# A change to a kernel

A Trainium2 kernel in raw Bass. Each change is traced through the code before it is run; then its result is given, and at the end why.

## The inputs

From the reference program:

~~~python
D_MODEL = 1024
BATCH = 1
SEQ = 1024
DEPTH = 1
EPS = 1e-6
NEG_INF = -1e30
A_HEADS = 8
A_HEAD_DIM = 64
A_WIDTH = A_HEADS * A_HEAD_DIM
DILATED_PATTERNS = ((128, 1), (512, 4), (2048, 16))
A_BLOCK = 64
REL_BUCKETS = 32
REL_MAX_DISTANCE = 1024
B_HEADS = 8
B_Q_LORA = 256
B_KV_LORA = 128
B_QK_NOPE = 64
B_QK_ROPE = 32
B_V_DIM = 64
B_WIDTH = B_HEADS * B_V_DIM
ROPE_THETA = 10000.0
B_Q_BLOCK = 128
MIX_WIDTH = A_WIDTH + B_WIDTH
IN_PROJ_WIDTH = 3 * A_WIDTH + B_Q_LORA + B_KV_LORA + B_QK_ROPE
N_GROUPS = 4
EXPERTS_PER_GROUP = 8
N_EXPERTS = N_GROUPS * EXPERTS_PER_GROUP
TOP_K_IN_GROUP = 2
EXPERT_FF = 256
MOE_BLOCK = 128
GRID_W = 64
HEAD_DIM = 128
LA_HEADS = 8
LA_DIM = LA_HEADS * HEAD_DIM
CONV_K = 5
CHUNK = 64
ATT_HEADS = 8
KV_HEADS = 2
GQA_GROUP = ATT_HEADS // KV_HEADS
ATT_Q_DIM = ATT_HEADS * HEAD_DIM
ATT_KV_DIM = KV_HEADS * HEAD_DIM
Q_BLOCK = 128
MEM_TOKENS = 256
MEM_HEADS = 4
MEM_HEAD_DIM = D_MODEL // MEM_HEADS
_drawn_inputs = setup_inputs
def setup_inputs(seed=0):
    out = dict(first_inputs(seed))
    for name, value in second_inputs(seed + 1).items():
        if name != "x":
            out[name + "_2"] = value
    return out
def setup_inputs(seed=0):
    import zlib
    import numpy as np
    out = dict(_drawn_inputs(seed))
    spreads = {}
    factors = {'g_out_a': 2.722,
     'b_router_group': 5.368,
     'b_router_expert': 7.312,
     'la_norm_w_2': 4.455,
     'q_norm_w_2': 8.0,
     'k_norm_w_2': 8.0,
     'b_gate_2': 8.0,
     'mix_post_norm_2': 3.63,
     'mem_pre_norm_2': 4.589,
     'mem_kv_norm_2': 2.867,
     'mem_post_norm_2': 13.056,
     'ffn_pre_norm_2': 11.03,
     'ffn_post_norm_2': 22.835}
    for name, (base, spread) in spreads.items():
        noise = np.random.default_rng([zlib.crc32(name.encode()), seed]).standard_normal(out[name].shape)
        drawn = base * np.exp(spread * noise) if base else spread * noise
        out[name] = __import__('jax').numpy.asarray(drawn.astype(out[name].dtype))
    for name, factor in factors.items():
        out[name] = (out[name] * factor).astype(out[name].dtype)
    return out
~~~

## The kernel

This version passes the check below. Parts that the changes do not touch are left out, as marked.

~~~python
from contextlib import ExitStack, contextmanager
import numpy as np
import concourse.bass as bass
from concourse import mybir
F32 = mybir.dt.float32
F32R = mybir.dt.float32r
I32 = mybir.dt.int32
U32 = mybir.dt.uint32
ALU = mybir.AluOpType
ACT = mybir.ActivationFunctionType
AX = mybir.AxisListType
P = 128
# ... lines 13 to 37 left out
        before = self.n
# ... lines 39 to 44 left out
class Stage:
    used = []
    def __init__(self, nc, name):
        self.nc, self.name, self.ctx, self.sems, self.pool_sems = nc, name, ExitStack(), [], 0
        self.place = {}
# ... lines 50 to 59 left out
    def sb(self, name, shape, dt=F32):
        tensor = self.ctx.enter_context(self.nc.sbuf_tensor(f"{self.name}_{name}", list(shape), dt))
        self.place[name] = self.nc.sbuf_base - 4 * int(np.prod(shape[1:]))
        return tensor
    def over(self, name, shape, dt, under, skip):
        return self.nc.alloc_sbuf_tensor_at(f"{self.name}_{name}", list(shape), dt, offset=self.place[under] + 4 * skip)
# ... lines 66 to 80 left out
def attend_heads(nc, name, ident_dram, heads):
    NT = T // P
# ... lines 83 to 103 left out
    with Stage(nc, name) as st:
# ... lines 105 to 131 left out
        with nc.Block() as block:
# ... lines 133 to 187 left out
            def _(pe):
                def score(n):
                    j, t = divmod(n, NT)
# ... lines 191 to 233 left out
                def turn_back(m):
                    j, i = divmod(m, GROUP // 2)
# ... lines 236 to 257 left out
            def _(act):
# ... lines 259 to 268 left out
                for n in range(U + 5):
# ... lines 270 to 275 left out
                    if 2 <= n < U + 2:
                        i = n - 2
                        m, u = divmod(i, 2)
# ... lines 279 to 284 left out
                    if n < U:
                        j, t = divmod(n, NT)
# ... lines 287 to 299 left out
            def _(dve):
# ... lines 301 to 310 left out
                for n in range(U + 6):
                    if n < U:
                        j, t = divmod(n, NT)
# ... lines 314 to 329 left out
                    if 2 <= n < U + 2:
                        i = n - 2
                        m, u = divmod(i, 2)
# ... lines 333 to 337 left out
                    if n >= GROUP + 5 and (n - 5) % GROUP == 0:
                        w = (n - 5) // GROUP - 1
                        j, t = divmod(w * GROUP, NT)
# ... lines 341 to 415 left out
def out_layers(nc, name, a, ident_dram, mixed, x1, xrows, logits, blank):
    NT, KC = T // P, D // P
# ... lines 418 to 420 left out
    with Stage(nc, name) as st:
# ... lines 422 to 425 left out
        x_new, x_n = st.sb("x_new", [P, 3, D]), st.sb("x_n", [P, 2, D])
# ... lines 427 to 438 left out
        w_in = st.sems_of("w_in", 2)
        mix_in, x_in, x_stored = st.sems_of("mix_in", 3), st.sems_of("x_in", 3), st.sems_of("x_stored", 3)
        n_stored = st.sems_of("n_stored", 2)
        w_hi_set, w_split, r_scaled, r_hi_set, r_split = (st.sem(s) for s in ("w_hi_set", "w_split", "r_scaled", "r_hi_set", "r_split"))
# ... lines 443 to 448 left out
        with nc.Block() as block:
            @block.sync
            def _(sp):
# ... lines 452 to 455 left out
                def load_x(t):
# ... lines 457 to 459 left out
                    sp.dma_start(x_new[:, t % 3], a["x"][t * P:(t + 1) * P, :]).then_inc(x_in[t % 3], 16)
                def load_piece(q):
                    if q >= 2:
                        sp.wait_ge(w_split, 2 * (q - 1))
                    src = a["w_out"][2 * q * P:(2 * q + 2) * P, :].rearrange("(k p) n -> p k n", p=P)
                    sp.dma_start(w_raw[:, q % 2], src).then_inc(w_in[q % 2], 16)
# ... lines 466 to 482 left out
                for t in range(NT):
# ... lines 484 to 486 left out
                    sp.dma_start(x1[t * P:(t + 1) * P, :], x_new[:, t % 3]).then_inc(x_stored[t % 3], 16)
# ... lines 488 to 500 left out
            def _(dve):
# ... lines 502 to 509 left out
                def low_weights(q):
                    dve.wait_ge(w_hi_set, 2 * (q + 1))
                    for i in range(2):
                        k = 2 * q + i
                        dve.scalar_tensor_tensor(out=w_lo[:, k], in0=w_raw[:, q % 2, i], scalar=gcol[:, k:k + 1], in1=w_hi[:, k].bitcast(F32),
                                                 op0=ALU.mult, op1=ALU.subtract).then_inc(w_split, 1)
# ... lines 516 to 520 left out
                def add_x(t):
                    dve.wait_ge(x_in[t % 3], 16 * (t // 3 + 1))
                    dve.wait_ge(mm_done, t + 1)
                    for h in range(2):
                        half = slice(h * BANK, (h + 1) * BANK)
                        dve.tensor_tensor(x_new[:, t % 3, half], x_new[:, t % 3, half], ps[:, h], ALU.add).then_inc(x_added, 1)
# ... lines 527 to 559 left out
            def _(act):
# ... lines 561 to 580 left out
                def high_weights(q):
                    act.wait_ge(w_in[q % 2], 16 * (q // 2 + 1))
# ... lines 583 to 585 left out
                def norm_x(t):
# ... lines 587 to 590 left out
                    act.activation(scratch[:], x_new[:, t % 3], ACT.Square, accum_out=xstat[:, 0, t:t + 1]).then_inc(x_squared, 1)
                    act.wait_ge(x_squared, t + 1)
                    act.activation(xstat[:, 1, t:t + 1], xstat[:, 0, t:t + 1], ACT.Sqrt, bias=eps[:, 0:1], scale=1.0 / D).then_inc(x_rooted, 1)
                def scale_x(t):
# ... lines 595 to 598 left out
                    act.activation(x_n[:, t % 2], x_new[:, t % 3], ACT.Copy, scale=xstat[:, 2, t:t + 1]).then_inc(x_scaled, 1)
# ... lines 600 to 635 left out
            def _(pe):
# ... lines 637 to 643 left out
                def group(t):
# ... lines 645 to 647 left out
                    for k in range(KC):
                        if t == 0:
                            pe.wait_ge(w_split, k + 1)
# ... lines 651 to 692 left out
def mixture(nc, name, ident_dram, logits, b_g, b_e, rows_dram, earlier_dram, token_ids, xn_rows, gain, kept, w_gate_up, w_down, out_rows):
    NE, NG, OV = N_EXPERTS, N_GROUPS, OVERFLOW
    NT, EG = T // P, NE // NG
# ... lines 696 to 700 left out
    with Stage(nc, name) as st:
# ... lines 702 to 714 left out
        before = st.sb("before", [P, NT + 1, NE])
# ... lines 716 to 742 left out
        x_hi, x_lo, w_hi_set, w_split = (st.sem(s) for s in ("x_hi", "x_lo", "w_hi_set", "w_split"))
# ... lines 744 to 753 left out
        with nc.Block() as block:
            @block.sync
            def _(sp):
                def load_gate_up(n, e):
                    if n >= GR:
                        sp.wait_ge(w_split, KC * (n - GR + 1))
# ... lines 760 to 805 left out
            def _(dve):
# ... lines 807 to 821 left out
                def low_weights(n, ks):
                    if n >= 2:
                        dve.wait_ge(gu_done, n - 1)
                    for k in ks:
                        dve.wait_ge(w_hi_set, KC * n + k + 1)
                        dve.scalar_tensor_tensor(out=w_lo[:, n % 2, k], in0=wgu[:, n % GR, k], scalar=gcol[:, k:k + 1], in1=w_hi[:, n % 2, k].bitcast(F32),
                                                 op0=ALU.mult, op1=ALU.subtract).then_inc(w_split, 1)
# ... lines 829 to 1017 left out
            def _(pe):
# ... lines 1019 to 1025 left out
                def gate_up(n):
# ... lines 1027 to 1029 left out
                    for k in range(KC):
                        pe.wait_ge(w_split, KC * n + k + 1)
# ... lines 1032 to 1114 left out
def delta(nc, name, ident_dram, masks_dram, levels_dram, qkvT, zs, norm_w, g_rows, vectors, out, H, rows_in, row_weights, cos, sin, rows_out):
    T = qkvT.shape[1]
    NT, D = T // P, P
# ... lines 1118 to 1125 left out
    with Stage(nc, name) as st:
# ... lines 1127 to 1141 left out
        S, vn = st.sb("S", [P, 2, P]), st.sb("vn", [P, 2, P])
# ... lines 1143 to 1215 left out
        with nc.Block() as block:
# ... lines 1217 to 1385 left out
            def _(dve):
# ... lines 1387 to 1478 left out
                def row_step(m):
                    r, k = divmod(m, 5)
# ... lines 1481 to 1494 left out
                    elif k == 2:
# ... lines 1496 to 1502 left out
                    elif k == 3:
# ... lines 1504 to 1522 left out
                for w in range(H):
                    for i in range(BATCHES):
# ... lines 1525 to 1527 left out
                        if w and i < SCANS:
                            scan_react(w - 1, *divmod(i, 2))
# ... lines 1530 to 1540 left out
                        elif i < ROW_STEPS:
# ... lines 1542 to 1549 left out
            def _(act):
# ... lines 1551 to 1615 left out
                for w in range(H):
                    for i in range(BATCHES):
# ... lines 1618 to 1622 left out
                        elif phase == HALF:
# ... lines 1624 to 1639 left out
                        elif i % 5 == 1:
# ... lines 1641 to 1659 left out
            def _(pe):
                def gram(h, j):
# ... lines 1662 to 1667 left out
                    elif j >= 2:
# ... lines 1669 to 1674 left out
                def turn_values(h, j):
# ... lines 1676 to 1678 left out
                    elif j < 2:
# ... lines 1680 to 1689 left out
                def batch(w, lev, phase, b):
# ... lines 1691 to 1701 left out
                    elif phase == HALF:
# ... lines 1703 to 1756 left out
                for w in range(H):
                    for i in range(BATCHES):
                        batch(w, *level_of(i))
                        if w and i < SCANS:
                            scan(w - 1, *divmod(i, 2))
# ... lines 1762 to 1782 left out
D = 1024
# ... lines 1784 to 1794 left out
FF = 2816
FRONT_PLAN = ("l", "v", "q", "k")
def front_layers(nc, name, a, ident_dram, v_rows, qkT, lat_v, lat_qkT, bias_rows, skew):
    NT, KC = T // P, D // P
# ... lines 1799 to 1806 left out
    CHUNKS = len(FRONT_PLAN)
# ... lines 1808 to 1815 left out
    with Stage(nc, name) as st:
# ... lines 1817 to 1847 left out
        x_in, w_in = st.sems_of("x_in", 3), st.sems_of("w_in", 2)
        rooted, inverted, xn_set, turned, x_hi, x_lo = (st.sem(s) for s in ("rooted", "inverted", "xn_set", "turned", "x_hi", "x_lo"))
        squared, w_hi_set, w_split, mm_done = (st.sem(s) for s in ("squared", "w_hi_set", "w_split", "mm_done"))
# ... lines 1851 to 1862 left out
        with nc.Block() as block:
            @block.sync
            def _(sp):
# ... lines 1866 to 1869 left out
                def load_piece(n):
                    c, q = divmod(n, PIECES)
# ... lines 1872 to 1874 left out
                    else:
                        sp.wait_ge(w_split, 2 * (n - 1))
                    src = a["w_in"][2 * q * P:(2 * q + 2) * P, at:at + wid].rearrange("(k p) n -> p k n", p=P)
                    sp.dma_start(w_raw[:, n % 2, :, 0:wid], src).then_inc(w_in[n % 2], 16)
# ... lines 1879 to 1882 left out
                def store_group(G):
                    R = G - NT
                    c, g = divmod(G, NT)
# ... lines 1886 to 1888 left out
                    else:
                        j, h = divmod(g, 2)
                        dst = qkT[starts[FRONT_PLAN[c]] + j * P:starts[FRONT_PLAN[c]] + (j + 1) * P, h * BANK:(h + 1) * BANK]
                    sp.dma_start(dst, y[:, R % 2]).then_inc(y_stored[R % 2], 16)
                def store_heads(n):
                    t, b = divmod(n, BATCH)
# ... lines 1895 to 1900 left out
                def table_step(m):
                    h, out = divmod(m, 2)
# ... lines 1903 to 1937 left out
                for p in range(POSITIONS + 3):
                    G = NT + p
                    c, g = divmod(G, NT)
# ... lines 1941 to 1965 left out
            def _(dve):
# ... lines 1967 to 1976 left out
                def low_weights(n):
                    c, q = divmod(n, PIECES)
                    wid = columns(c)[1]
                    dve.wait_ge(w_hi_set, 2 * (n + 1))
                    for i in range(2):
                        k = 2 * q + i
                        dve.scalar_tensor_tensor(out=w_lo[:, c % 2, k, 0:wid], in0=w_raw[:, n % 2, i, 0:wid], scalar=gcol[:, k:k + 1],
                                                 in1=w_hi[:, c % 2, k, 0:wid].bitcast(F32), op0=ALU.mult, op1=ALU.subtract).then_inc(w_split, 1)
# ... lines 1985 to 2053 left out
                for p in range(POSITIONS + 3):
                    G = NT + p
                    c, g = divmod(G, NT)
# ... lines 2057 to 2069 left out
            def _(act):
# ... lines 2071 to 2080 left out
                def high_weights(n):
                    c, q = divmod(n, PIECES)
                    wid = columns(c)[1]
                    act.wait_ge(w_in[n % 2], 16 * (n // 2 + 1))
# ... lines 2085 to 2150 left out
                for p in range(POSITIONS + 3):
                    G = NT + p
                    c, g = divmod(G, NT)
# ... lines 2154 to 2166 left out
            def _(pe):
# ... lines 2168 to 2174 left out
                def half_group(G, half):
                    c, g = divmod(G, NT)
                    kind, wid = FRONT_PLAN[c], columns(c)[1]
                    if half == 0:
# ... lines 2179 to 2182 left out
                        elif G < NT + 2 and G - 2 < NT:
# ... lines 2184 to 2186 left out
                    for k in range(half * KC // 2, (half + 1) * KC // 2):
                        if g == 0 and k % 2 == 0:
                            pe.wait_ge(w_split, 2 * (PIECES * c + k // 2 + 1))
                        for part, (xx, ww) in enumerate(((xT_hi, w_hi), (xT_hi, w_lo), (xT_lo, w_hi))):
# ... lines 2191 to 2193 left out
                            else:
                                j, h = divmod(g, 2)
# ... lines 2196 to 2227 left out
                def turn_heads(n):
                    t, b = divmod(n, BATCH)
# ... lines 2230 to 2275 left out
def middle_layers(nc, name, a, ident_dram, x1, expert_rows, kept, x2, qkvT, z, rest, masks_dram, g_rows, vectors):
    NT, KC = T // P, D // P
# ... lines 2278 to 2282 left out
    CHUNKS = len(MID_PLAN)
# ... lines 2284 to 2290 left out
        kind = MID_PLAN[c]
# ... lines 2292 to 2297 left out
    with Stage(nc, name) as st:
# ... lines 2299 to 2320 left out
        gain_in, const_in, wide_in, ready, w_scaled, w_hi_set, w_split = (st.sem(s) for s in ("gain_in", "const_in", "wide_in", "ready", "w_scaled", "w_hi_set", "w_split"))
        w_in, bank_out = st.sems_of("w_in", 4), st.sems_of("bank_out", 4)
# ... lines 2323 to 2325 left out
        with_a, with_b, root1_set, r1_set, x_new, root2_set, r2_set, xn_set = (
            st.sem(s) for s in ("with_a", "with_b", "root1_set", "r1_set", "x_new", "root2_set", "r2_set", "xn_set"))
# ... lines 2328 to 2353 left out
        with nc.Block() as block:
            @block.sync
            def _(sp):
                def load_piece(piece):
                    c, q = divmod(piece, 4)
                    at, wid = columns(c)
                    if c:
                        sp.wait_ge(w_split, piece - 3)
                    src = w_all[2 * q * P:(2 * q + 2) * P, at:at + wid].rearrange("(k p) n -> p k n", p=P)
                    sp.dma_start(w_raw[:, 2 * q:2 * q + 2, 0:wid], src).then_inc(w_in[q], 16)
# ... lines 2364 to 2426 left out
            def _(pool):
# ... lines 2428 to 2433 left out
                def low_weights(piece):
                    c, q = divmod(piece, 4)
                    wid = columns(c)[1]
                    pool.wait_ge(w_hi_set, piece + 1)
                    pool.tensor_tensor(w_lo[:, c % 2, 2 * q:2 * q + 2, 0:wid], w_raw[:, 2 * q:2 * q + 2, 0:wid],
                                       w_hi[:, c % 2, 2 * q:2 * q + 2, 0:wid].bitcast(F32), ALU.subtract).then_inc(w_split, 1)
# ... lines 2440 to 2470 left out
            def _(dve):
# ... lines 2472 to 2479 left out
                def new_x(t):
# ... lines 2481 to 2485 left out
                    dve.scalar_tensor_tensor(out=xs(t), in0=xs(t), scalar=stat[:, 2, t:t + 1], in1=wide[:], op0=ALU.mult, op1=ALU.mult).then_inc(x_new, 1)
# ... lines 2487 to 2524 left out
                def gate_step(step):
# ... lines 2526 to 2532 left out
                    elif step == 1:
# ... lines 2534 to 2539 left out
                    elif step == 2:
# ... lines 2541 to 2577 left out
                for c, kind in enumerate(MID_PLAN):
                    if c == 0:
                        continue
                    for g in range(sizes[c]):
# ... lines 2582 to 2585 left out
                        elif kind == "ab":
# ... lines 2587 to 2590 left out
                        elif g % 2:
# ... lines 2592 to 2597 left out
            def _(act):
                ch = Chain(act, act_steps)
                def high_weights(piece):
                    c, q = divmod(piece, 4)
                    wid = columns(c)[1]
                    act.wait_ge(w_in[q], 16 * (c + 1))
# ... lines 2604 to 2616 left out
                def second_root(t):
                    act.wait_ge(x_new, t + 1)
# ... lines 2619 to 2726 left out
            def _(pe):
# ... lines 2728 to 2746 left out
                def group(c, g):
# ... lines 2748 to 2752 left out
                    for k in range(KC):
                        if g == 0 and k % 2 == 0:
                            pe.wait_ge(w_split, 4 * c + k // 2 + 1)
                        for part, (xx, ww) in enumerate(((xT_hi, w_hi), (xT_hi, w_lo), (xT_lo, w_hi))):
# ... lines 2757 to 2759 left out
                            elif kind[0] in "zt":
# ... lines 2761 to 2794 left out
TAIL_PLAN = (("mk", 2, 4), ("mv", 2, 2), ("outa", 2, 8), ("outb", 2, 8), ("out2", 2, 8), ("mq", 2, 8), ("mo", 2, 8), ("ffu", 1, 8))
SSQ0, SSQ1, BIAS1, ROOT1, R1, SSQ2, ROOT2, R2 = range(8)
def closing_layers(nc, name, a, ident_dram, x2, o_a, o_b, gate_in, out):
    NT, KC = T // P, D // P
    KB = FF // P
    STEPS = 2 * KB
    WINO = FF // (2 * P) - 1
# ... lines 2802 to 2804 left out
    CHUNKS, GROUPS = len(plan), first[-1]
    SPLIT = 4 * CHUNKS
    DOWN = SPLIT + 7 * WINO
# ... lines 2808 to 2832 left out
    def loads_of(piece):
        c, q = divmod(piece, 4)
        return 16 * (c + 1) if c < CHUNKS - 1 else 16 * (CHUNKS + 1)
    def quarter_in(m):
        return 16 * (CHUNKS + 2 + m)
    def down_in(i):
        return 16 * (CHUNKS + 2 + WINO + i // 4)
    with Stage(nc, name) as st:
# ... lines 2841 to 2871 left out
        quarter = lambda q: w_raw[:, 2 * q:2 * q + 2].rearrange("p a (b n) -> p (a b) n", n=2 * P)
        sum_raw = scratch[:].rearrange("p a b -> p (a b)")[:, 0:2 * BANK].rearrange("p (k n) -> p k n", n=2 * P)
        factor = (quarter(0), quarter(1), quarter(0), quarter(2), quarter(3), sum_raw, quarter(1))
# ... lines 2875 to 2888 left out
        const_in, eps_set, w_hi_set, w_split = (st.sem(s) for s in ("const_in", "eps_set", "w_hi_set", "w_split"))
        w_in, bank_out, x_in, x_stored, gate_sem, ya_in = (st.sems_of(s, 4) for s in ("w_in", "bank_out", "x_in", "x_stored", "gate_in", "ya_in"))
# ... lines 2891 to 2894 left out
        ssq0_set, bias1_set, root1_set, x_new, root2_set, xn_set = (st.sem(s) for s in ("ssq0_set", "bias1_set", "root1_set", "x_new", "root2_set", "xn_set"))
# ... lines 2896 to 2901 left out
        x_diff, x_sum, w_sum, p1_kept, sum_kept, gate_set, silu_set, up_set, hid_set = (
            st.sem(s) for s in ("x_diff", "x_sum", "w_sum", "p1_kept", "sum_kept", "gate_set", "silu_set", "up_set", "hid_set"))
# ... lines 2904 to 2912 left out
        def all_read(eng, s, i):
            m, place = divmod(s, 7)
            eng.wait_ge((p1_kept, gate_set, sum_kept, sum_kept, hid_set, up_set, gate_set)[place],
                        (2, 4, 6, 6, 4, 4, 4)[place] * m + (0, 0, 0, 2, 0, 2, 2)[place] + i + 1)
# ... lines 2917 to 2923 left out
        with nc.Block() as block:
            @block.sync
            def _(sp):
                def load_piece(piece):
                    c, q = divmod(piece, 4)
                    if piece >= 4:
                        sp.wait_ge(w_split, piece - 3)
                    kind, n, _ = plan[c]
                    w = a[{"mk": "w_mkv_2", "mv": "w_mkv_2", "outa": "w_out_a_2", "outb": "w_out_b_2", "out2": "w_out_2", "mq": "w_mq_2",
                           "mo": "w_mo_2", "ffu": "w_ffn_in_2"}[kind]]
                    at, wid = (n * BANK + (D if kind == "mv" else 0), BANK) if kind != "ffu" else (n * BANK // 2, BANK // 2)
                    for j in range(BANK // wid):
                        src = w[2 * q * P:(2 * q + 2) * P, at + j * FF:at + j * FF + wid].rearrange("(k p) n -> p k n", p=P)
                        sp.dma_start(w_raw[:, 2 * q:2 * q + 2, j * wid:(j + 1) * wid], src).then_inc(w_in[q], 16)
                def load_quarter(m, q):
                    if m == 0:
                        sp.wait_ge(w_split, SPLIT - 3 + q)
                    else:
                        sp.wait_ge(w_split, SPLIT + 7 * (m - 1) + (7, 7, 4, 6)[q])
                    at = q // 2 * FF + (m + 1) * 2 * P
                    src = a["w_ffn_in_2"][q % 2 * BANK:(q % 2 + 1) * BANK, at:at + 2 * P].rearrange("(k p) n -> p k n", p=P)
                    sp.dma_start(quarter(q), src).then_inc(w_in[q], 16)
                def load_down(i):
                    q, k = i % 4, i % KB
                    if i < 4:
                        sp.wait_ge(w_split, SPLIT + 7 * (WINO - 1) + (7, 7, 4, 6)[q])
                    else:
                        sp.wait_ge(w_split, DOWN + i - 3)
                    sp.dma_start(w_raw[:, 2 * q:2 * q + 2].rearrange("p a b -> p (a b)"), a["w_ffn_out_2"][k * P:(k + 1) * P, :]).then_inc(w_in[q], 16)
# ... lines 2953 to 2966 left out
                def load_hidden(i):
# ... lines 2968 to 2970 left out
                    else:
                        product_over(sp, 7 * (WINO - 1) + 2)
# ... lines 2973 to 2988 left out
                for c, (kind, n, groups) in enumerate(plan):
                    for g in range(groups):
# ... lines 2991 to 3046 left out
                        for q in pieces_of(kind, g):
                            if c + 2 < CHUNKS:
                                load_piece(4 * (c + 2) + q)
                            elif c + 2 == CHUNKS:
                                load_quarter(0, q)
                        if kind == "ffu" and g % 4 >= 2:
# ... lines 3053 to 3056 left out
                for m in range(WINO):
                    for q in (2, 3, 0, 1):
                        if m + 1 < WINO:
                            load_quarter(m + 1, q)
                    if m + 1 == WINO:
                        for i in (2, 3, 0, 1):
                            load_down(i)
                        for u in range(4):
                            sp.wait_ge(x_stored[u], 64)
                        for i in range(8):
                            load_hidden(i)
                        for i in range(4, 8):
                            load_down(i)
                    for half in range(2):
                        for i in range(2):
                            sp.wait_ge(hid_set, 4 * m + 2 * half + i + 1)
                            slot = hidden_row(m, half, i)
                            sp.dma_start(hidT[(2 * m + 2 + i) * P:(2 * m + 3 + i) * P, half * BANK:(half + 1) * BANK], rows[:, slot]).then_inc(hid_stored[slot], 16)
                product_over(sp, 7 * (WINO - 1) + 5)
                for t in range(4):
                    sp.dma_start(xn[:, t], x4[t * P:(t + 1) * P, :]).then_inc(x4_in[t], 16)
                sp.wait_ge(hid_set, 4 * WINO)
                load_gains("ffn_post_norm_2")
                for i in range(8, STEPS):
                    load_down(i)
                    load_hidden(i)
                    if STEPS - 6 <= i < STEPS - 2:
                        t = i - (STEPS - 6)
                        sp.wait_ge(out_set, t + 1)
                        sp.dma_start(out[t * P:(t + 1) * P, :], xn[:, t]).then_inc(out_stored[t], 16)
                for t in range(4):
                    sp.wait_ge(out_stored[t], 16)
                    sp.dma_start(xn[:, t], x4[(4 + t) * P:(5 + t) * P, :]).then_inc(x4_in[t], 16)
                for t in range(4):
                    sp.wait_ge(out_set, 4 + t + 1)
                    sp.dma_start(out[(4 + t) * P:(5 + t) * P, :], xn[:, t]).then_inc(out_stored[t], 16)
                for t in range(4):
                    sp.wait_ge(out_stored[t], 32)
            @block.gpsimd
            def _(pool):
                pool.memset(eps[:], EPS).then_inc(eps_set, 1)
                def low_weights(piece):
                    q = piece % 4
                    pool.wait_ge(w_hi_set, piece + 1)
                    pool.tensor_tensor(halves(w_lo, piece), w_raw[:, 2 * q:2 * q + 2], halves(w_hi, piece).bitcast(F32), ALU.subtract).then_inc(w_split, 1)
# ... lines 3102 to 3107 stand in the diff
                def add_bias(k):
                    b = k // 8
                    pool.wait_ge(bias_in[b % 2], 16 * (b // 2 + 1))
                    pool.wait_ge(gate_sem[k % 4], 16 * (k // 4 + 1))
                    pool.tensor_tensor(gate_slot(k % 4), gate_slot(k % 4), scratch[:, b % 2], ALU.add).then_inc(biased, 1)
                for piece in range(4):
                    low_weights(piece)
                for c, (kind, n, groups) in enumerate(plan):
                    for g in range(groups):
                        if (kind, n, g) == ("mv", 1, 1):
                            add_bias(0)
                            add_bias(1)
                        if kind in ("outa", "outb") and first[c] + g - GATED0 + 2 < 32:
                            add_bias(first[c] + g - GATED0 + 2)
                        for q in pieces_of(kind, g):
# ... lines 3123 to 3129 stand in the diff
                for u in range(4):
                    pool.wait_ge(x_stored[u], 64)
# ... lines 3132 to 3138 stand in the diff
            def _(dve):
                ch = Chain(dve, dve_steps)
                def low_x(tau):
                    at = column_of(tau)
                    dve.wait_ge(x_hi, tau + 1)
                    dve.tensor_tensor(xT_lo[:, :, at:at + P], tp[:, tau % 2], xT_hi[:, :, at:at + P].bitcast(F32), ALU.subtract).then_inc(x_lo, 1)
                def normed_x(e, src, dst, gain):
                    dve.wait_ge(root2_set, e + 1)
                    ch.link(dve.reciprocal(stat[:, R2, e:e + 1], stat[:, ROOT2, e:e + 1]))
                    dve.scalar_tensor_tensor(out=dst, in0=src, scalar=stat[:, R2, e:e + 1], in1=gain, op0=ALU.mult, op1=ALU.mult).then_inc(xn_set, 1)
                def residual(layer, t, G):
                    e = 2 + NT * layer + t
                    dve.wait_ge(root1_set, e - 1)
                    ch.link(dve.reciprocal(stat[:, R1, e:e + 1], stat[:, ROOT1, e:e + 1]))
                    r = stat[:, R1, e:e + 1]
                    dve.scalar_tensor_tensor(out=scratch[:, t % 2], in0=ps[:, 4 + G % 4], scalar=r, in1=gains[:, 0, BANK:], op0=ALU.mult,
                                             op1=ALU.mult).then_inc(bank_out[G % 4], 1)
                    ch.add(dve.scalar_tensor_tensor(out=rows[:, t], in0=rows[:, t], scalar=r, in1=gains[:, 0, 0:BANK], op0=ALU.mult, op1=ALU.mult))
                    taken(dve, G)
                    dve.wait_ge(x_in[t % 4], 16 * (2 * layer + t // 4 + 1))
                    dve.tensor_tensor(ring[:, t % 4, BANK:], ring[:, t % 4, BANK:], scratch[:, t % 2], ALU.add)
                    ch.wait()
                    dve.tensor_tensor(ring[:, t % 4, 0:BANK], ring[:, t % 4, 0:BANK], rows[:, t], ALU.add).then_inc(x_new, 1)
                def final(t):
                    e = 2 + 2 * NT + t
                    u = t % 4
                    y = rows[:, 2 * u:2 * u + 2].rearrange("p a b -> p (a b)")
                    dve.wait_ge(y_root, t + 1)
                    ch.link(dve.reciprocal(stat[:, R1, e:e + 1], stat[:, ROOT1, e:e + 1]))
                    ch.link(dve.scalar_tensor_tensor(out=y, in0=y, scalar=stat[:, R1, e:e + 1], in1=gains[:, 0], op0=ALU.mult, op1=ALU.mult))
                    dve.wait_ge(x4_in[u], 16 * (t // 4 + 1))
                    dve.tensor_tensor(xn[:, u], xn[:, u], y, ALU.add).then_inc(out_set, 1)
                def keep_right(t):
                    u = t % 4
                    dve.wait_ge(y_done, t + 1)
                    if t < 4:
                        for slot in (2 * u, 2 * u + 1):
                            dve.wait_ge(hid_stored[slot], 16 * (6 if slot < 4 else 5))
                    dve.tensor_copy(rows[:, 2 * u + 1], ps[:, 2 * u + 1]).then_inc(y_right, 1)
                def low_hidden(i):
                    dve.wait_ge(hid_hi, i + 1)
                    dve.tensor_tensor(xT_lo[:, i % 8, 0:BANK], ring[:].rearrange("p a (b n) -> p (a b) n", n=BANK)[:, i % 8],
                                      xT_hi[:, i % 8, 0:BANK].bitcast(F32), ALU.subtract).then_inc(hid_lo, 1)
                def attend():
                    scale = MEM_DIM ** -0.5
                    def low_o(b):
                        qb, h = divmod(b, MEM_HEADS)
                        for dh in range(2):
                            dst = (slice(None), 2 * h + dh, slice(qb * BANK, (qb + 1) * BANK))
                            dve.wait_ge(o_hi, 2 * b + dh + 1)
                            dve.tensor_tensor(xT_lo[dst], ps[:, b % 2 * 2 + dh], xT_hi[dst].bitcast(F32), ALU.subtract).then_inc(o_lo, 1)
                    for n in range(UNITS + 1):
                        if n < UNITS:
                            u = n % 4
                            dve.wait_ge(scored, n + 1)
                            ch.link(dve.tensor_reduce(soft[:, 0, u:u + 1], s_ps(n), AX.X, ALU.max))
                            if n >= 4:
                                dve.wait_ge(exped, n - 3)
                            dve.tensor_scalar(soft[:, 1, u:u + 1], soft[:, 0, u:u + 1], -scale, None, ALU.mult).then_inc(topped, 1)
                        if n:
                            u = (n - 1) % 4
                            dve.wait_ge(exped, n)
                            ch.link(dve.reciprocal(soft[:, 3, u:u + 1], soft[:, 2, u:u + 1]))
                            dve.tensor_scalar(p_[:, u], p_[:, u], soft[:, 3, u:u + 1], None, ALU.mult).then_inc(normed, 1)
# ... lines 3203 to 3227 stand in the diff
                    for u in range(4):
                        dve.wait_ge(x_stored[u], 64)
                    dve.wait_ge(x_lo, TURNS)
                    dve.wait_ge(xn_set, 2 + 2 * NT)
                    ch.link(dve.tensor_tensor(t1_raw, f32(r12[0]), f32(r11[0]), ALU.subtract))
                    dve.wait_ge(x_diff, 1)
                    ch.link(dve.tensor_tensor(t1_raw, t1_raw, t2_raw, ALU.add))
                    ch.link(dve.tensor_tensor(t2_raw, f32(r22[0]), t1_raw, ALU.subtract))
                    dve.tensor_tensor(t2_raw, t2_raw, f32(r22[1]), ALU.add).then_inc(x_sum, 1)
                    dve.wait_ge(x_sum, 1)
                    ch.link(dve.tensor_tensor(t4_raw, f32(r21[0]), t2_raw, ALU.subtract))
                    low_sum(t2, 1, t2_raw)
                def x_sums_last():
                    dve.wait_ge(x_diff, 2)
                    ch.link(dve.tensor_tensor(t3_raw[:], f32(r22[0]), f32(r12[0]), ALU.subtract))
                    dve.tensor_tensor(t3_raw[:], t3_raw[:], t3_rest[:], ALU.add).then_inc(x_sum, 1)
                    dve.tensor_tensor(t4_raw, t4_raw, f32(r21[1]), ALU.add).then_inc(x_sum, 1)
                    low_sum(t3, 2, t3_raw[:])
                    low_sum(t4, 3, t4_raw)
                    low_sum(t1, 4, t1_raw)
                def low_sum(t, count, raw):
                    dve.wait_ge(x_hi, TURNS + count)
                    dve.tensor_tensor(t[1], raw, t[0].bitcast(F32), ALU.subtract).then_inc(x_lo, 1)
                def gate_first(m):
                    for i in range(2):
                        slot = hidden_row(m, 0, i)
                        if m:
                            dve.wait_ge(hid_stored[slot], 16 * ((m + 1) // 2))
                        dve.wait_ge(p1_kept, 2 * m + i + 1)
                        product_over(dve, 7 * m + 1, i)
                        dve.tensor_tensor(rows[:, slot], bank_of(7 * m + 1, i), first_kept(i), ALU.add).then_inc(gate_set, 1)
                def sums_second(m):
                    for i in range(2):
                        dve.wait_ge(p1_kept, 2 * m + i + 1)
                        if m:
                            dve.wait_ge(gate_set, 4 * (m - 1) + 2 + i + 1)
                        product_over(dve, 7 * m + 2, i)
                        dve.tensor_tensor(second_kept(i), bank_of(7 * m + 2, i), first_kept(i), ALU.add).then_inc(sum_kept, 1)
                def sums_third(m):
                    for i in range(2):
                        dve.wait_ge(sum_kept, 6 * m + i + 1)
# ... lines 3269 to 3310 left out
                for c, (kind, n, groups) in enumerate(plan):
# ... lines 3312 to 3315 left out
                    for g in range(groups):
                        G = first[c] + g
                        bank = ps[:, 4 + G % 4]
                        if kind == "mk":
                            dve.wait_ge(mm_done, G + 1)
                            dve.tensor_copy(kT[:, 4 * n + g], bank[:, 0:MEM]).then_inc(bank_out[G % 4], 1)
                        elif kind == "mv":
                            dve.wait_ge(mm_done, G + 1)
                            dve.tensor_copy(vv[:, g, n * BANK:(n + 1) * BANK], bank).then_inc(bank_out[G % 4], 1)
                        elif kind in ("outa", "outb"):
                            k = G - GATED0
                            dst = rows[:, g] if (kind, n) != ("outb", 1) else mixed_slot(g % 4)
                            if (kind, n) != ("outa", 0) and (kind, n) != ("outb", 1):
                                dve.wait_ge(ya_stored[g], 16 if kind == "outa" else 32)
                            if (kind, n) == ("outb", 1):
                                dve.wait_ge(turned, BOTH if g < 4 else BOTH + g - 3)
                            dve.wait_ge(sig, k + 1)
                            dve.wait_ge(mm_done, G + 1)
                            dve.tensor_tensor(dst, bank, gate_slot(k % 4), ALU.mult).then_inc(bank_out[G % 4], 1)
                            if kind == "outb":
                                dve.wait_ge(ya_in[k % 4], 16 * ((k - 16) // 4 + 1))
                                taken(dve, G)
                                dve.tensor_tensor(dst, dst, ya_slot(k % 4), ALU.add).then_inc(both_set, 1)
                        elif kind in ("out2", "mo") and n == 0:
                            e = 2 + NT * (kind == "mo") + g
                            dve.wait_ge(ssq0_set, e - 1)
                            dve.tensor_scalar(stat[:, BIAS1, e:e + 1], stat[:, SSQ0, e:e + 1], 1.0 / D, EPS, ALU.mult, ALU.add).then_inc(bias1_set, 1)
                        elif kind in ("out2", "mo"):
                            residual(int(kind == "mo"), g, G)
                        if kind in ("mq", "ffu") and n == 0 and g == 0:
                            layer = int(kind == "ffu")
                            normed_x(2 + NT * layer + 7, ring[:, 3], xn[:, 3], gains[:, 1])
                        if kind == "mq" and g % 2 == 0:
                            j, h = g % 4, g // 4
                            if n == 0:
                                dve.wait_ge(x_new, 2 * j + h + 1)
                            else:
                                dve.wait_ge(turned, X4N)
                            dve.wait_ge(mm_done, G + 1)
                            dve.tensor_copy(query(4 * n + j, h), bank).then_inc(bank_out[G % 4], 1)
                        for tau in turns_after(kind, n, g):
                            low_x(tau)
# ... lines 3358 to 3366 stand in the diff
                            slot = g // 4 * 2 + g % 4 - 2
                            taken(dve, G - 2)
                            dve.wait_ge(mm_done, G + 1)
                            dve.tensor_tensor(rows[:, slot], rows[:, slot], bank, ALU.mult).then_inc(bank_out[G % 4], 1)
                    if (kind, n) == ("mq", 1):
                        attend()
                x_sums_last()
# ... lines 3374 to 3386 stand in the diff
                for i in range(4):
                    low_hidden(i)
                dve.wait_ge(gain_in, 96)
                for i in range(4, STEPS):
                    if i == KB + 7:
                        for t in range(4):
                            keep_right(t)
                        for t in range(4):
                            final(t)
                    low_hidden(i)
                for t in range(4, 8):
                    keep_right(t)
                    if t > 4:
                        final(t - 1)
                final(7)
            @block.scalar
            def _(act):
                ch = Chain(act, act_steps)
                def high_weights(piece):
                    c, q = divmod(piece, 4)
                    act.wait_ge(w_in[q], loads_of(piece))
                    if c >= 2:
                        act.wait_ge(mm_done, first[c - 1])
                    act.activation(halves(w_hi, piece), w_raw[:, 2 * q:2 * q + 2], ACT.Copy).then_inc(w_hi_set, 1)
                def high_factor(s):
                    m, place = divmod(s, 7)
                    if place in (0, 1, 4):
                        act.wait_ge(w_in[(0, 1, 0, 0, 3)[place]], quarter_in(m))
                    else:
                        act.wait_ge(w_sum, 4 * m + {2: 3, 3: 2, 5: 1, 6: 4}[place])
                    if s >= 6:
                        product_over(act, s - 6)
                    elif s >= 2:
                        act.wait_ge(mm_done, first[CHUNKS])
                    else:
                        act.wait_ge(mm_done, first[CHUNKS - 1])
                    act.activation(slot_of(w_hi, s), factor[place], ACT.Copy).then_inc(w_hi_set, 1)
                def high_sum(count):
                    if count == 0:
                        act.wait_ge(x_sum, 1)
                        src, dst = t2_raw, t2[0]
                    elif count == 2:
# ... lines 3429 to 3431 left out
                    elif count == 1:
# ... lines 3433 to 3450 left out
                def high_down(i):
                    act.wait_ge(w_in[i % 4], down_in(i))
                    if i >= 8:
                        step_over(act, i - 8)
                    else:
                        product_over(act, 7 * (WINO - 1) + (1, 2, 3, 4, 4, 4, 5, 6)[i])
# ... lines 3457 to 3464 left out
                def root_of_new(layer, t):
                    e = 2 + NT * layer + t
                    dst = (x3, x4)[layer]
                    act.wait_ge(x_new, e - 1)
# ... lines 3469 to 3483 left out
                def high_hidden(i):
# ... lines 3485 to 3487 left out
                    else:
                        product_over(act, 7 * (WINO - 1) + i // 4)
# ... lines 3490 to 3506 left out
                def attend():
                    scale = MEM_DIM ** -0.5
                    def high_o(b):
                        qb, h = divmod(b, MEM_HEADS)
# ... lines 3511 to 3513 left out
                    for n in range(UNITS + 1):
# ... lines 3515 to 3520 left out
                        if n:
                            b, i = divmod(n - 1, 4)
# ... lines 3523 to 3539 left out
                for c, (kind, n, groups) in enumerate(plan):
                    for g in range(groups):
# ... lines 3542 to 3559 left out
                        if kind in ("mq", "ffu") and n == 0 and g == 0:
                            root_of_new(int(kind == "ffu"), 7)
                        if kind == "mq" and g % 2:
                            j, h = g % 4, g // 4
                            if n == 0:
                                act.wait_ge(x_new, 2 * j + h + 1)
# ... lines 3566 to 3569 left out
                        if kind == "ffu" and g % 4 < 2:
                            slot = g // 4 * 2 + g % 4
                            act.wait_ge(x_new, 2 * NT)
# ... lines 3573 to 3578 left out
                        if kind == "ffu" and g in (1, 2):
# ... lines 3580 to 3587 left out
                for m in range(WINO):
                    for place in range(7):
                        s = 7 * m + place
                        if place == 0:
                            keep_first(m)
                        if place == 1:
                            silu_of(m, 0)
                        if place == 6:
                            silu_of(m, 1)
                        if s + 6 < 7 * WINO:
                            high_factor(s + 6)
                        if m == WINO - 1 and place:
                            high_down(place - 1)
                        if m == WINO - 1 and place >= 3:
                            high_hidden(place - 3)
# ... lines 3603 to 3617 left out
            def _(pe):
                pe.wait_ge(const_in, 16)
                def turn_x(tau):
# ... lines 3621 to 3626 left out
                    elif tau < X3N:
# ... lines 3628 to 3677 left out
                turns = {"mk": OA, "outa": OA, "outb": OB, "out2": BOTH, "mq": X3N, "ffu": X4N}
                for c, (kind, n, groups) in enumerate(plan):
                    for g in range(groups):
# ... lines 3681 to 3683 left out
                        elif kind in ("outa", "outb", "out2") and n == 0:
                            pe.wait_ge(x_lo, turns[kind] + g + 1)
                        elif kind in ("mq", "ffu") and n == 0 and g % 4 == 0:
                            pe.wait_ge(x_lo, turns[kind] + g + 4)
                        elif kind == "mo" and n == 0 and g % 4 == 0:
# ... lines 3689 to 3691 left out
                        for k in range(KC):
                            if g == 0 and k % 2 == 0:
                                pe.wait_ge(w_split, 4 * c + k // 2 + 1)
                            for part, (xx, ww) in enumerate(((xT_hi, w_hi), (xT_hi, w_lo), (xT_lo, w_hi))):
                                w = ww[:, c % 2, k]
                                if kind in ("mk", "mq", "ffu"):
# ... lines 3698 to 3709 left out
                for m in range(WINO):
                    for place in range(7):
                        s = 7 * m + place
                        pe.wait_ge(w_split, SPLIT + s + 1)
                        if m == 0 and 2 <= place < 6:
                            pe.wait_ge(x_lo, TURNS + place - 1)
                        xx_hi, xx_lo = moving[place]
# ... lines 3717 to 3727 left out
                for i in range(STEPS):
                    half, k = divmod(i, KB)
                    pe.wait_ge(w_split, DOWN + i + 1)
                    pe.wait_ge(hid_lo, i + 1)
                    for t in range(4) if i else (2, 3, 0, 1):
                        if i == 0:
                            all_read(pe, 7 * (WINO - 1) + (5, 6, 3, 4)[t], 1)
# ... lines 3735 to 3813 left out
_INS = ["x", "g_attn_norm", "w_in", "rel_bias", "g_q_latent", "w_q_up", "g_kv_latent", "w_kv_up", "g_out_a", "g_out_b", "w_out",
# ... lines 3815 to 3842 left out
~~~

## The check

Each version is built for the chip and then run in the instruction-level simulator with its race detector on. The run must end, and the outputs must be finite and agree with the reference within bounds. A version can fail by a data race, a semaphore race, a deadlock, NaN or inf, wrong values, a read of memory that it has not written, or a refusal by the build. The simulator fills memory that was never written with NaN and refuses most reads of bytes that still belong to an earlier tile.

## Change 1, to the kernel above

~~~diff
--- before.py
+++ after.py
@@ -3102,6 +3102,25 @@
                 def low_factor(s):
                     pool.wait_ge(w_hi_set, SPLIT + s + 1)
                     pool.tensor_tensor(slot_of(w_lo, s), factor[s % 7], slot_of(w_hi, s).bitcast(F32), ALU.subtract).then_inc(w_split, 1)
+                def factors(m, which):
+                    if which == 0:
+                        for q in (2, 3):
+                            pool.wait_ge(w_in[q], quarter_in(m))
+                        if m:
+                            pool.wait_ge(w_split, SPLIT + 7 * (m - 1) + 6)
+                        pool.tensor_tensor(sum_raw, quarter(2), quarter(3), ALU.add).then_inc(w_sum, 1)
+                    elif which == 1:
+                        pool.wait_ge(w_in[0], quarter_in(m))
+                        pool.wait_ge(w_sum, 4 * m + 1)
+                        pool.tensor_tensor(quarter(2), quarter(0), quarter(2), ALU.subtract).then_inc(w_sum, 1)
+                    elif which == 2:
+                        pool.wait_ge(w_split, SPLIT + 7 * m + 1)
+                        pool.wait_ge(w_sum, 4 * m + 2)
+                        pool.tensor_tensor(quarter(0), sum_raw, quarter(0), ALU.subtract).then_inc(w_sum, 1)
+                    else:
+                        pool.wait_ge(w_split, SPLIT + 7 * m + 2)
+                        pool.wait_ge(w_sum, 4 * m + 3)
+                        pool.tensor_tensor(quarter(1), quarter(1), quarter(0), ALU.subtract).then_inc(w_sum, 1)
                 def low_down(i):
                     pool.wait_ge(w_hi_set, DOWN + i + 1)
                     pool.tensor_tensor(down_slot(w_lo, i), w_raw[:, 2 * (i % 4):2 * (i % 4) + 2], down_slot(w_hi, i).bitcast(F32), ALU.subtract).then_inc(w_split, 1)
@@ -3123,7 +3142,11 @@
                             if c + 1 < CHUNKS:
                                 low_weights(4 * (c + 1) + q)
                         if kind == "ffu" and g in (0, 1):
+                            if g == 0:
+                                factors(0, 0)
+                                factors(0, 1)
                             low_factor(g)
+                            factors(0, 2 + g)
                 pool.wait_ge(x_lo, TURNS)
                 pool.wait_ge(mm_done, first[CHUNKS - 1])
                 pool.wait_ge(xn_set, 2 + 2 * NT)
@@ -3132,7 +3155,13 @@
                 for at, (u, v) in enumerate(((x_of(xT_lo, 0, 1), x_of(xT_lo, 0, 0)), (x_of(xT_lo, 1, 1), x_of(xT_lo, 0, 1)))):
                     pool.tensor_tensor((t2_raw, t3_rest[:])[at], u.bitcast(F32), v.bitcast(F32), ALU.subtract).then_inc(x_diff, 1)
                 for s in range(2, 7 * WINO):
+                    m, place = divmod(s, 7)
                     low_factor(s)
+                    if place == 6 and m + 1 < WINO:
+                        factors(m + 1, 0)
+                        factors(m + 1, 1)
+                    if place < 2:
+                        factors(m, 2 + place)
                 for i in range(STEPS):
                     low_down(i)
             @block.vector
@@ -3203,25 +3232,6 @@
                         if n % 4 == 3 and n >= 7:
                             low_o((n - 7) // 4)
                     low_o(7)
-                def factors(m, which):
-                    if which == 0:
-                        for q in (2, 3):
-                            dve.wait_ge(w_in[q], quarter_in(m))
-                        if m:
-                            dve.wait_ge(w_split, SPLIT + 7 * (m - 1) + 6)
-                        dve.tensor_tensor(sum_raw, quarter(2), quarter(3), ALU.add).then_inc(w_sum, 1)
-                    elif which == 1:
-                        dve.wait_ge(w_in[0], quarter_in(m))
-                        dve.wait_ge(w_sum, 4 * m + 1)
-                        dve.tensor_tensor(quarter(2), quarter(0), quarter(2), ALU.subtract).then_inc(w_sum, 1)
-                    elif which == 2:
-                        dve.wait_ge(w_split, SPLIT + 7 * m + 1)
-                        dve.wait_ge(w_sum, 4 * m + 2)
-                        dve.tensor_tensor(quarter(0), sum_raw, quarter(0), ALU.subtract).then_inc(w_sum, 1)
-                    else:
-                        dve.wait_ge(w_split, SPLIT + 7 * m + 2)
-                        dve.wait_ge(w_sum, 4 * m + 3)
-                        dve.tensor_tensor(quarter(1), quarter(1), quarter(0), ALU.subtract).then_inc(w_sum, 1)
                 f32 = lambda v: v.bitcast(F32)
                 r11, r21, r12, r22 = ((x_of(xT_hi, j, k), x_of(xT_lo, j, k)) for j, k in ((0, 0), (1, 0), (0, 1), (1, 1)))
                 def x_sums_first():
@@ -3358,9 +3368,6 @@
                         if kind in ("out2", "mo") and n == 1 and g:
                             layer = int(kind == "mo")
                             normed_x(2 + NT * layer + g - 1, ring[:, (g - 1) % 4], xn[:, (g - 1) % 4], gains[:, 1])
-                        if (kind, g) == ("ffu", 2):
-                            for which in range(4):
-                                factors(0, which)
                         if (kind, g) == ("ffu", 4):
                             x_sums_first()
                         if kind == "ffu" and g % 4 >= 2:
@@ -3374,13 +3381,8 @@
                 for m in range(WINO):
                     gate_first(m)
                     sums_second(m)
-                    if m + 1 < WINO:
-                        for which in range(3):
-                            factors(m + 1, which)
                     sums_third(m)
                     hidden_first(m)
-                    if m + 1 < WINO:
-                        factors(m + 1, 3)
                     up_second(m)
                     gate_second(m)
                     hidden_second(m)
~~~

### Trace

Step 1. The hunks in order.
- Hunk 1 (3102): defines `factors(m, which)` on the gpsimd queue. It touches `sum_raw` (a view of `scratch`), `quarter(0..3)` (views of `w_raw`), and semaphores `w_in`, `w_split`, `w_sum`.
- Hunk 2 (3123): at `ffu` g 0, Pool issues `factors(0, 0)`, `factors(0, 1)`, `low_factor(0)`, `factors(0, 2)`. At g 1 it issues `low_factor(1)`, `factors(0, 3)`.
- Hunk 3 (3132): in the `s` loop, `factors(m + 1, 0)` and `(m + 1, 1)` follow place 6, and `factors(m, 2 + place)` follows places 0 and 1.
- Hunk 4 (3203): the DVE definition goes.
- Hunk 5 (3358): the DVE calls at `ffu` g 2, all four of `m = 0`, go.
- Hunk 6 (3374): the DVE calls for `m + 1` go.

Step 2. Legality. All operands are SBUF fp32, and no PSUM is involved. The Trainium skill allows GpSimd elementwise work on SBUF. `quarter` and `sum_raw` are both viewed as 4 by 256 per partition: `sum_raw` takes `2 * BANK` = 1024 elements, since `P` = 128 and `BANK` = 512. No shape or space changes. This is closed.

Step 3. Does Pool wait for itself in the first trip? `factors(0, 0)` waits `w_in[2]` and `w_in[3]` at `quarter_in(0)`. These loads wait `w_split` at `SPLIT - 1` and `SPLIT`, which the four `ffu` pieces of `low_weights` supply during the preceding chunk. `factors(0, 1)` waits `w_sum` 1, just produced. `low_factor(0)` waits `w_hi_set` at `SPLIT + 1`, from ACT's `high_factor(0)`, which needs only `w_in[0]` and an `mm_done` count. `factors(0, 2)` waits `w_split` at `SPLIT + 1`, just produced, and `w_sum` 2. `low_factor(1)` and `factors(0, 3)` run likewise, with `w_split` at `SPLIT + 2` and `w_sum` 3. No printed wait points forward in Pool's own order.

Step 4. Later trips. For `s` = 2, `high_factor(2)` waits `w_sum` 3, already issued; place 3 waits 2, place 5 waits 1, place 6 waits 4. After `s` = 6, `w_split` reaches `SPLIT + 7`. The loads of quarters 2, 3, 0, 1 for `m` = 1 wait `SPLIT` plus 4, 6, 7, 7, all met. `factors(1, 0)` also waits `SPLIT + 6`. At `s` = 7, `low_factor(7)` comes before `factors(1, 2)`, which waits `SPLIT + 8`. The last trip, `m` = WINO - 1, is guarded by `m + 1 < WINO`. The printed order closes without a cycle.

Step 5. Same-engine read after write on Pool. The Trainium skill warns that consecutive Pool instructions do not synchronise the Q7 cores. Each `factors` operand keeps its partitions, and each dependency has a `w_sum` wait (4m+1, 4m+2, 4m+3). The overwrite of `quarter(0)` waits for `low_factor(0)` through `w_split`, and that of `quarter(1)` for `low_factor(1)`. The refill of `sum_raw` at `m + 1` waits `SPLIT + 7m + 6`, which is past `low_factor` of place 5. `factors(m, 2)` also read `sum_raw`, and its `w_sum` is awaited by `factors(m, 3)`. These hazards are covered.

Step 6. `w_sum` as a semaphore. Only Pool increments it now. Each of the four waits for its predecessor. Across rounds, `high_factor` of place 6 waits `4m + 4` before `w_hi_set` lets `low_factor` pass, and `factors(m + 1, 0)` comes after that. Each threshold has one way of being met.

Step 7. Removed ordering: who used `sum_raw`'s bytes before? `sum_raw` is `scratch` flattened, elements 0 to 1023, so it is `scratch[:, 0]` and `scratch[:, 1]`, given rows of 512. `residual` on DVE writes `scratch[:, t % 2]` with `in1=gains[:, 0, BANK:]`, then reads it in `dve.tensor_tensor(ring[:, t % 4, BANK:], ring[:, t % 4, BANK:], scratch[:, t % 2], ALU.add)`. For `mo`, n 1, this runs with t 0 to 7. The last, t = 7, uses `scratch[:, 1]`. The old `factors(0, 0)` ran at `ffu` g 2 on the same DVE queue, after all of these and after waits at later groups. It carried no wait for `residual` itself. The moved copy carries none either.

Step 8. Does some chain still order `residual(1, 7)` before Pool's first write?
- The `w_in[2]` and `w_in[3]` loads: SP issues `load_quarter(0, q)` when `c + 2 == CHUNKS`. TAIL_PLAN ends `mo` 0, `mo` 1, `ffu` 0 by its (name, count, groups) rows, so that is during `mo` n 1. The `w_split` wait there is for weights of the `ffu` chunk only.
- Those weights: ACT's `high_weights` waits `mm_done` at `first[c - 1]` with c = CHUNKS - 1, which is the start of `mo` n 1, not its end.
- ACT's first wait on the last `x_new` is `root_of_new(1, 7)`, which stands at `ffu` g 0. The `ffu` weight pieces precede that in the chunk loop, as `low_weights(4 * (c + 1) + q)` does on Pool.
- Pool itself: its printed waits between the `ffu` pieces and `factors(0, 0)` hold no `x_new`, `bank_out` or `mm_done`. The `mm_done` and `x_lo` waits come after the `ffu` groups.

Step 9. Numbers. `residual(1, 7)` ends by bringing `x_new` to 2·NT = 16. Pool's first write to `sum_raw` needs `w_split` at `SPLIT` and quarters 2 and 3 loaded. Both can hold while PE is still on the later groups of `mo` n 1. The write covers `scratch[:, 1]`, which DVE may still write or read for t = 7 (and perhaps `scratch[:, 0]` for t = 6). Lines 2991 to 3046 on SP and the act lines around `high_weights` are left out. No SP wait on `x_new` before `load_quarter` is printed.

Step 10. Does `high_factor(0)`'s `mm_done` at `first[CHUNKS - 1]` help? It reaches Pool only through `low_factor(0)`, which follows `factors(0, 0)` and `factors(0, 1)`. Even then it counts matmuls, not the DVE reads. It does not close the question.

Step 11. Other removed neighbours. `x_sums_first`, `gate_first` and the rest on DVE touch `w_sum` nowhere in the printed lines. `up_second` and similar bodies are left out.

Step 12. Weighing. Waits, counts and Pool's own hazards hold in what is printed. The one unordered pair is Pool's first write of `sum_raw` against DVE's use of `scratch` in `residual(1, 7)`. A race detector would report it whatever the values turn out to be. The expected result is a data race; should the timing also overlap, wrong values would follow later.

Verdict before the run: it fails with a data race (chance of passing: 13 in 100).

### Result

The version failed with a data race.

~~~text
RaceCondition: Single-core race (core 0)
WRITE(end_scratch) without proper synchronization with prior op READ(end_scratch) which is DVE instruction #3472, but this WRITE is only synchronized with DVE instructions through #3468.
Prior Instruction I-35887 : DVE TensorTensor wait:S[end_x_in0]>=64 out=[dt.float32@end_ring_set+512:[[4096, 128], [1, 512]]] in=[dt.float32@end_ring_set+512:[[4096, 128], [1, 512]], dt.float32@end_scratch_set:[[1536, 128], [1, 512]]] op=AluOpType.add 
Current Instruction I-34705 :  PL TensorTensor wait:S[end_w_in3]>=272 out=[dt.float32@end_scratch_set:[[1536, 128], [1, 1024]]] in=[dt.float32@end_w_raw_set+2048:[[4096, 128], [1, 1024]], dt.float32@end_w_raw_set+3072:[[4096, 128], [1, 1024]]] op=AluOpType.add  update:S[end_w_sum]++1
Prior Instruction Traceback:
  File 
~~~

## Trying a fix

Steps 7 to 9 found this. The prior read waits `x_in[0]` at 64, so it is `residual(1, 4)` reading `scratch[:, 0]`; the current write is `factors(0, 0)`, waiting `w_in[3]` at 272. Pool needs the last residual's completion; `xn_set` at `2 + 2 * NT` follows it on DVE.

~~~diff
--- before.py
+++ after.py
@@ -3144,4 +3144,5 @@
                         if kind == "ffu" and g in (0, 1):
                             if g == 0:
+                                pool.wait_ge(xn_set, 2 + 2 * NT)
                                 factors(0, 0)
                                 factors(0, 1)
~~~

The last `normed_x` stands after `residual(1, 7)` on DVE and waits for ACT's root, so its `xn_set` count of 18 covers every residual access to `scratch`. Pool has already issued all `ffu` pieces of `low_weights`, so the printed path to that count needs nothing later from Pool. The risk is another ordering that the DVE calls used to supply to a left-out user of `scratch` or `w_raw`; the printed waits suggest none. Chance of passing: 85 in 100.

The patched version passed the check.

The run confirms that waiting for `xn_set` at `2 + 2 * NT` closes the reported race; the patched version was not run on a chip. The patch cures the fault. Its wait also orders `factors(0, 0)` after ACT's root and the last `normed_x`. For the printed DVE accesses to `scratch`, `x_new` at `2 * NT` would be enough. Most of `root_of_new` is left out, so the printed lines do not show whether ACT uses the same bytes.

## Why change 1 failed

The deciding rule is the message's: a write must be ordered after prior reads of its bytes. Before the change, the write stood on DVE's own queue at `ffu` g 2, behind every `residual` and behind the last `normed_x`, whose wait for ACT's root covers them.

A chip could be harmed too: the skill says engines run in parallel and unsynchronised access to the same memory is a real hazard. Pool could replace a row before DVE adds it. Actual chip values: not run.

The trace in hindsight. Steps 7 to 9 decided it, with the right buffer, the right moved line and the missing wait.

Step 6 is false where it says "Each of the four waits for its predecessor". `which == 0` has no `w_sum` wait; for m > 0 it is ordered after its predecessor through `w_hi_set`, which `low_factor` of place 6 awaits, as that step's next sentence argues.

Step 12 is false where it says "The one unordered pair" is the one with `residual(1, 7)`. The run stopped at an earlier call, and Pool's known order ended before that call's read, so the calls after it were unordered as well.

Step 9 rested partly on left-out SP and act lines; the result shows that no wait there closes the gap. The patched version passed, so the closures of steps 3 to 6 and the open bodies of step 11 raised nothing in the simulator.

To carry over. When work moves from one engine's queue to another, list the conflicting accesses to the same bytes that the old queue's order or its waits had covered, before and after the moved work, aliased temporaries such as `scratch` under `sum_raw` included. For each, find an order that still holds from the new queue, by a wait or by a chain of waits.
